# Two modulated layers: Hyena convolution with S5 scan, then differential attention

A Trainium2 kernel in Tile, and a series of changes to it. Each change is traced through the code, then its result is given.

The kernel normalises and modulates 512 token rows, projects them, runs a Hyena long convolution and a bidirectional S5 scan over eight channel tiles, and then a second layer with differential attention. Weights stream from DRAM through `wpool` and are split by `wchunk` into a high and a low float32r part, which PE multiplies into PSUM. In pool `pa` the S5 work is cut into 16 blocks: `s5_params(b)` builds the matrices `GT`, `O`, `e` and, for every odd `b`, the tile `T` by way of `d_k`, while `s5_scan(b)` consumes them. The generator `mod_steps` is stepped between these parts by `run(modq, 8)` and computes later modulation rows. Tile derives the semaphores and slot waits from the tile accesses, so a tag's `bufs` decides how far one part may run ahead of another.

## The inputs

The reference program's inputs, by name, type and shape:

~~~text
x: float32 [1, 256, 2048]
c: float32 [1, 2048]
ctx: float32 [1, 256, 2048]
c_ctx: float32 [2048]
mod_w: float32 [2, 2048, 6144]
mod_b: float32 [2, 6144]
norm_w: float32 [2, 2048]
ev_in_w: float32 [1, 2048, 6144]
ev_out_w: float32 [1, 2048, 2048]
hy_conv_w: float32 [1, 3, 3072]
hy_conv_b: float32 [1, 3072]
hy_w1: float32 [1, 33, 64]
hy_b1: float32 [1, 64]
hy_w2: float32 [1, 64, 64]
hy_b2: float32 [1, 64]
hy_w3: float32 [1, 64, 4096]
hy_b3: float32 [1, 4096]
hy_freq: float32 [1, 2, 64]
hy_skip: float32 [1, 2, 1024]
s5_a_re: float32 [1, 2, 64, 64]
s5_a_im: float32 [1, 2, 64, 64]
s5_log_dt: float32 [1, 2, 64]
s5_b_re: float32 [1, 2, 64, 64, 16]
s5_b_im: float32 [1, 2, 64, 64, 16]
s5_c_re: float32 [1, 2, 64, 16, 64]
s5_c_im: float32 [1, 2, 64, 16, 64]
s5_d: float32 [1, 1024]
s5_glu_w: float32 [1, 1024, 1024]
s5_glu_b: float32 [1, 1024]
od_in_w: float32 [1, 2048, 8192]
od_out_w: float32 [1, 2048, 2048]
da_q_norm: float32 [1, 64]
da_k_norm: float32 [1, 64]
da_lq1: float32 [1, 64]
da_lk1: float32 [1, 64]
da_lq2: float32 [1, 64]
da_lk2: float32 [1, 64]
da_subln: float32 [1, 128]
~~~

## The kernel

This version passes the check below. Parts that the changes do not touch are left out, as marked.

~~~python
import math
import numpy as np
import concourse.bass as bass
import concourse.tile as tile
from concourse import mybir
F32 = mybir.dt.float32
FR = mybir.dt.float32r
AF = mybir.ActivationFunctionType
OP = mybir.AluOpType
AX = mybir.AxisListType
PSUM = bass.MemoryType.PSUM
DRAM = bass.MemoryType.DRAM
EPS = 1e-6
PI2 = 2.0 * math.pi
CW = (6.28125, 0.0019350051879882812, 3.0199159819e-07)
MAGIC = 12582912.0
LAM_INIT = 0.8 - 0.6 * math.exp(-0.3)
COL = {}
_o = 0
for _n, _w in (("c", 32), ("nw", 32), ("mb", 96), ("cw", 72), ("cb", 24), ("skip", 16), ("glub", 8)):
    COL[_n] = (_o, _o + _w)
    _o += _w
NCOL = _o
def program(nc, tc, I, out, dbg=None):
    V, A, G, PE = nc.vector, nc.scalar, nc.gpsimd, nc.tensor
    SP = nc.sync
# ... lines 27 to 29 left out
    with es:
        const = es.enter_context(tc.tile_pool(name="const", bufs=1))
        dram = es.enter_context(tc.tile_pool(name="dram", bufs=1, space=DRAM))
        hpool = es.enter_context(tc.tile_pool(name="hpool", bufs=1))
        wpool = es.enter_context(tc.tile_pool(name="wpool", bufs=2))
        d_hs = dram.tile([8, 128, 2, 2, 2, 128], F32, name="d_hs")
        d_u = dram.tile([1024, 8, 64], F32, name="d_u")
        d_y = dram.tile([1024, 8, 64], F32, name="d_y")
        d_k = dram.tile([64, 16, 15, 16], F32, name="d_k")
        d_sg = dram.tile([8, 128, 512], F32, name="d_sg")
        d_hy = dram.tile([8, 128, 512], F32, name="d_hy")
        d_m = dram.tile([4, 2, 2048], F32, name="d_m")
        d_x1 = dram.tile([256, 2048], F32, name="d_x1")
        cst = const.tile([128, 11, 128], F32, name="cst")
        SP.dma_start(cst, I["cst"].rearrange("p (a b) -> p a b", a=11))
        col = const.tile([128, NCOL], F32, name="col")
# ... lines 46 to 49 left out
        ones = const.tile([128, 128], F32, name="ones")
        V.memset(ones, 1.0)
        def cc(n):
            return col[:, COL[n][0]:COL[n][1]]
        def rstd(pool, ss, n, w):
            m = pool.tile([128, w], F32, name="rs_m", tag="rs_m")
            V.tensor_scalar(m, ss, 1.0 / n, EPS, op0=OP.mult, op1=OP.add)
            s = pool.tile([128, w], F32, name="rs_s", tag="rs_s")
            A.activation(s, m, AF.Sqrt)
            r = pool.tile([128, w], F32, name="rs_r", tag="rs_r")
            V.reciprocal(r, s)
            for _ in range(2):
                t = pool.tile([128, w], F32, name="rs_t", tag="rs_t")
# ... lines 63 to 69 left out
        def wchunk(src):
            raw = wpool.tile([128, 1024], F32, name="wraw", tag="wraw", bufs=3)
            SP.dma_start(raw, src)
            hi = wpool.tile([128, 1024], FR, name="whi", tag="whi", bufs=3)
            A.activation(hi, raw, AF.Copy)
            lo = wpool.tile([128, 1024], FR, name="wlo", tag="wlo", bufs=2)
            wcount[0] += 1
            eng = G if share[0] and wcount[0] % share[0] == 0 else V
            eng.tensor_sub(lo, raw, hi.bitcast(F32))
            return hi, lo
        def expm1(x, t64):
            n = t64()
# ... lines 82 to 101 left out
            return p, e
        def split(hi, lo, x):
            A.activation(hi, x, AF.Copy)
            V.tensor_sub(lo, x, hi.bitcast(F32))
        def modulate(xs, kt, acol, scol, hi, lo, pool, pst, tts):
            n = 128 * len(tts)
            t0 = 128 * tts[0]
            pt = pst.tile([128, 512], F32, name="ptr", tag="ptr", bufs=2)
            for i, tt in enumerate(tts):
                PE.transpose(pt[:, i * 128:(i + 1) * 128], xs[tt][:, kt * 128:(kt + 1) * 128], ident)
            h = pool.tile([128, 512], F32, name="hfull", tag="hfull", bufs=2)
            for i in range(0, len(tts), 2):
                v = 1 if tts[i] < 2 else 0
                A.activation(h[:, i * 128:i * 128 + 256], pt[:, i * 128:i * 128 + 256], AF.Identity,
                             bias=scol[:, kt, v:v + 1], scale=acol[:, kt, v:v + 1])
            V.tensor_copy(hi[:, kt, t0:t0 + n], h[:, 0:n])
            V.tensor_sub(lo[:, kt, t0:t0 + n], h[:, 0:n], hi[:, kt, t0:t0 + n].bitcast(F32))
        sc = const.tile([128, 16, 32], F32, name="sc")
        V.memset(sc, 0.0)
        A.activation(sc[:, :, 0:2], cc("c").rearrange("p (k v) -> p k v", v=2), AF.Silu)
        def mod_block(b):
            layer, third = ((0, 2), (1, 0), (1, 1), (1, 2))[b // 4]
            return layer, third * 2048 + (b % 4) * 512, (1 if b >= 12 else 2)
        def mod_steps(lo, hi, pool, ps):
            for b in range(lo, hi):
                layer, c0, nv = mod_block(b)
                acc = [pool.tile([128, 512], F32, name="macc%d" % v, tag="macc%d" % v, bufs=1) for v in range(nv)]
                for kt in range(16):
                    raw = pool.tile([128, 512], F32, name="mraw", tag="mraw", bufs=2)
                    SP.dma_start(raw, I["mod_w"][layer, kt * 128:(kt + 1) * 128, c0:c0 + 512])
                    for v in range(nv):
                        if kt == 0:
                            V.tensor_scalar(acc[v], raw, sc[:, kt, v:v + 1], None, op0=OP.mult)
                        else:
                            V.scalar_tensor_tensor(acc[v], raw, sc[:, kt, v:v + 1], acc[v], op0=OP.mult, op1=OP.add)
                    if kt == 15:
                        p = ps()
                        for v in range(nv):
                            PE.matmul(p[32 * v:32 * v + 32, :], ones[:, 0:32], acc[v], start=True, stop=True, tile_position=(0, 32 * v))
                        for v in range(nv):
                            row = pool.tile([128, 512], F32, name="mrow", tag="mraw", bufs=2)[0:1, :]
                            SP.dma_start(row, I["mod_b"][layer:layer + 1, c0:c0 + 512])
                            V.tensor_add(row, row, p[32 * v:32 * v + 1, :])
                            SP.dma_start(d_m[b // 4, v:v + 1, (b % 4) * 512:(b % 4) * 512 + 512], row)
                    yield
        def run(gen, n):
            for _ in range(n):
                next(gen, None)
        h0 = [None, None]
        lbar = const.tile([128, 2, 64], F32, name="coef")
        PG = const.tile([128, 2, 64, 8], F32, name="PG")
        lam = const.tile([128, 2, 64], F32, name="lam")
        Q = const.tile([128, 6, 2, 64], F32, name="Q")
        R8 = const.tile([128, 64], F32, name="R8")
        psm = es.enter_context(tc.tile_pool(name="psm", bufs=1, space=PSUM))
        with tc.tile_pool(name="ini", bufs=1) as ini, tc.tile_pool(name="psi", bufs=1, space=PSUM) as psi:
            xs = []
            for tt in range(4):
                xt = ini.tile([128, 2048], F32, name="x%d" % tt)
                SP.dma_start(xt, (I["ctx"] if tt < 2 else I["x"])[(tt % 2) * 128:(tt % 2) * 128 + 128, :])
                xs.append(xt)
            sp = ini.tile([128, 3, 64], F32, name="s5p")
            SP.dma_start(sp, I["s5p"])
            for tt in range(4):
                ss = ini.tile([128, 1], F32, name="ss", tag="ss", bufs=2)
                sq = ini.tile([128, 2048], mybir.dt.bfloat16, name="sq", tag="sq", bufs=1)
# ... lines 168 to 170 left out
            modc = ini.tile([128, 2, 16, 2], F32, name="modc")
            acol = ini.tile([128, 16, 2], F32, name="acol")
            hi = hpool.tile([128, 16, 512], FR, name="hThi", tag="hi")
            lo = hpool.tile([128, 16, 512], FR, name="hTlo", tag="lo")
            h0 = (hi, lo)
            nch = 0
            for b in range(4):
                k4 = slice(4 * b, 4 * b + 4)
                for wh in range(2):
                    pg = psi.tile([128, 512], F32, name="pg", tag="pg", bufs=2)
                    for k2 in range(8):
                        ch = wpool.tile([128, 2, 512], F32, name="mch", tag=("wraw", "whi", "wlo", "wraw", "whi")[nch % 5], bufs=(3, 3, 2, 3, 3)[nch % 5])
                        nch += 1
                        SP.dma_start(ch, I["mod_w"][0, k2 * 256:(k2 + 1) * 256, wh * 2048 + b * 512:wh * 2048 + (b + 1) * 512]
                                     .rearrange("(a p) c -> p a c", p=128))
                        for a in range(2):
                            kt = 2 * k2 + a
                            r = kt % 4
                            PE.matmul(pg[32 * r:32 * r + 32, :], sc[:, kt, :], ch[:, a, :],
                                      start=(kt < 4), stop=(kt >= 12), tile_position=(0, 32 * r))
                    ms = ini.tile([128, 512], F32, name="ms", tag="ms", bufs=2)
                    V.tensor_copy(ms, pg)
                    pt = psi.tile([128, 512], F32, name="ptr", tag="ptr", bufs=2)
# ... lines 194 to 201 left out
                for kt in range(4 * b, 4 * b + 4):
                    modulate(xs, kt, acol, modc[:, 0], hi, lo, ini, psi, range(4))
            with tc.tile_pool(name="fil", bufs=1) as fil:
                w1 = fil.tile([33, 64], F32, name="fw1")
                A.dma_start(w1, I["hy_w1"])
                w2 = fil.tile([64, 64], F32, name="fw2")
                A.dma_start(w2, I["hy_w2"])
                feat = fil.tile([33, 256], F32, name="feat")
                A.dma_start(feat, I["feat"])
                fcol = fil.tile([64, 4], F32, name="fcol")
                A.dma_start(fcol, I["fcol"])
                def sin_layer(dst, pre, i):
                    fb = fil.tile([64, 1], F32, name="fb", tag="fb", bufs=2)
                    V.tensor_mul(fb, fcol[:, 2 * i:2 * i + 1], fcol[:, 2 * i + 1:2 * i + 2])
                    a = fil.tile([64, 256], F32, name="fa", tag="fa", bufs=1)
                    A.activation(a, pre, AF.Identity, bias=fb, scale=fcol[:, 2 * i + 1:2 * i + 2])
                    k = fil.tile([64, 256], F32, name="fk", tag="fk", bufs=1)
                    V.tensor_scalar(k, a, 1.0 / PI2, MAGIC, op0=OP.mult, op1=OP.add)
                    V.tensor_scalar(k, k, MAGIC, None, op0=OP.subtract)
                    for c in CW:
                        V.scalar_tensor_tensor(a, k, -c, a, op0=OP.mult, op1=OP.add)
                    V.tensor_scalar(a, a, math.pi, -math.pi, op0=OP.min, op1=OP.max)
                    A.activation(dst, a, AF.Sin)
                p1 = psi.tile([128, 512], F32, name="p3", tag="p3", bufs=1)[0:64, 0:256]
                PE.matmul(p1, w1, feat, start=True, stop=True)
                f1 = fil.tile([64, 256], F32, name="f1")
                sin_layer(f1, p1, 0)
                p2 = psi.tile([128, 512], F32, name="p3", tag="p3", bufs=1)[0:64, 0:256]
                PE.matmul(p2, w2, f1, start=True, stop=True)
                f2 = fil.tile([65, 256], F32, name="f2")
                V.memset(f2, 1.0)
                sin_layer(f2[0:64, :], p2, 1)
                for hf in range(2):
                    dec = fil.tile([128, 2, 512], F32, name="dec", tag="dec", bufs=1)
                    A.dma_start(dec, I["decay"][:, :, hf * 512:(hf + 1) * 512])
                    for o in range(2):
                        w3 = fil.tile([65, 2, 512], F32, name="fw3", tag="fw3", bufs=2)
                        A.dma_start(w3, I["w3b"].rearrange("k (o d c) -> k o d c", o=2, d=2)[:, o, :, hf * 512:(hf + 1) * 512])
                        ks = [[None, None], [None, None]]
                        l1 = fil.tile([128, 512], F32, name="l1", tag="l1", bufs=1)
                        for d in range(2):
                            for par in range(2):
                                p3 = psi.tile([128, 512], F32, name="p3", tag="p3", bufs=1)
                                PE.matmul(p3, f2[:, par::2], w3[:, d, :], start=True, stop=True)
                                kd = fil.tile([128, 512], F32, name="kd%d%d" % (d, par), tag="kd%d%d" % (d, par), bufs=1)
                                V.tensor_mul(kd, p3, dec[:, par, :])
                                if d == 1 and par == 0:
                                    V.memset(kd[0:1, :], 0.0)
# ... lines 250 to 252 left out
                                else:
                                    ab = fil.tile([128, 512], F32, name="ab", tag="ab", bufs=1)
                                    A.activation(ab, kd, AF.Abs)
                                    G.tensor_add(l1, l1, ab)
                        pl = psi.tile([128, 512], F32, name="p3", tag="p3", bufs=1)
                        PE.matmul(pl, ones, l1, start=True, stop=True)
                        rl = fil.tile([128, 512], F32, name="rl", tag="rl", bufs=1)
                        V.reciprocal(rl, pl)
                        sm, df = [], []
                        for par in range(2):
                            s_ = fil.tile([128, 512], F32, name="fs%d" % par, tag="fs%d" % par)
# ... lines 264 to 267 left out
                        hq = fil.tile([128, 4, 2, 2, 128], F32, name="hq", tag="hq")
                        for pm, (mo_c, mo_s) in enumerate(((cosO, sinO), (ncosO, nsinO))):
                            for ri, (me, mo, xx) in enumerate(((cosE, mo_c, sm), (sinE, mo_s, df))):
                                ph = psi.tile([128, 512], F32, name="ph", tag="ph", bufs=1)
# ... lines 272 to 275 left out
                        for q in range(4):
                            SP.dma_start(d_hs[hf * 4 + q, :, o], hq[:, q])
            with tc.tile_pool(name="s5i", bufs=1) as s5i:
                P8 = s5i.tile([128, 9, 2, 64], F32, name="P8")
                n_ = [0]
                def t64(w=64):
                    n_[0] += 1
                    return s5i.tile([128, w], F32, name="z%d" % n_[0], tag="z%d" % n_[0])
# ... lines 284 to 319 left out
                V.tensor_mul(P8[:, 1, 1, :], ez, s4)
                nr, m1, m2, ta, tb = t64(), t64(), t64(), t64(), t64()
                V.tensor_mul(nr, em, c4)
                V.tensor_add(nr, nr, cm)
# ... lines 324 to 328 left out
                for dst, (x, y), op in ((lbar[:, 0, :], (are, aim), OP.add), (lbar[:, 1, :], (aim, are), OP.subtract)):
                    if op == OP.add:
                        V.tensor_mul(ta, nr, are)
                        V.tensor_mul(tb, ni, aim)
                    else:
                        V.tensor_mul(ta, ni, are)
                        V.tensor_mul(tb, nr, aim)
                    V.tensor_tensor(ta, ta, tb, op=op)
                    V.tensor_mul(dst, ta, m2)
                tc1 = s5i.tile([128, 4, 2, 64], F32, name="tc1")
                tc2 = s5i.tile([128, 4, 2, 64], F32, name="tc2")
                def cmul(dst, a, b, n):
                    br = b[:, None, 0, :].to_broadcast([128, n, 64])
                    bi = b[:, None, 1, :].to_broadcast([128, n, 64])
                    for ri in range(2):
                        V.tensor_mul(tc1[:, 0:n, ri, :], a[:, :, ri, :], br)
                        V.tensor_mul(tc2[:, 0:n, ri, :], a[:, :, 1 - ri, :], bi)
                        V.tensor_tensor(dst[:, :, ri, :], tc1[:, 0:n, ri, :], tc2[:, 0:n, ri, :],
                                        op=(OP.subtract, OP.add)[ri])
# ... lines 348 to 350 left out
                uq = s5i.tile([128, 3, 2, 64], F32, name="uq")
# ... lines 352 to 356 left out
                for i in range(1, 6):
                    cmul(Q[:, i:i + 1], Q[:, i - 1:i], Q[:, i - 1], 1)
                V.tensor_mul(ta, ez, ez)
                V.tensor_mul(tb, ta, ta)
                V.tensor_mul(R8, tb, tb)
                for ri in range(2):
# ... lines 363 to 375 left out
        EW = I["ev_w"]
        def mm():
            return psm.tile([128, 512], F32, name="mm", tag="mm", bufs=2)
        def inproj(nt):
            ps = mm()
            for i in range(2):
                whi, wlo = wchunk(EW[nt, :, i * 1024:(i + 1) * 1024])
                for kt in range(8):
                    w = whi[:, kt * 128:(kt + 1) * 128]
                    PE.matmul(ps, w, hTh[:, 8 * i + kt, :], start=(i == 0 and kt == 0), stop=False)
                    PE.matmul(ps, w, hTl[:, 8 * i + kt, :], start=False, stop=False)
                for kt in range(8):
                    PE.matmul(ps, wlo[:, kt * 128:(kt + 1) * 128], hTh[:, 8 * i + kt, :], start=False, stop=(i == 1 and kt == 7))
            return ps
        with tc.tile_pool(name="pa", bufs=1) as pa, tc.tile_pool(name="psa", bufs=1, space=PSUM) as psa:
            Bst = pa.tile([128, 2, 4, 64], F32, name="Bst")
            G.memset(Bst, 0.0)
            def p5():
                return psa.tile([128, 4, 128], F32, name="s5", tag="s5", bufs=2)
            def t512(n, bufs=1):
                return pa.tile([128, 512], F32, name=n, tag=n, bufs=bufs)
            modq = mod_steps(0, 12, pa, lambda: psa.tile([128, 512], F32, name="pmod", tag="pmod", bufs=1))
            def s5_in(ct):
                ps = inproj(32 + ct)
                u = pa.tile([128, 8, 64], F32, name="ue", tag="cv0", bufs=2)
                A.activation(u, ps.rearrange("c (j l) -> c l j", l=8), AF.Copy)
                SP.dma_start(d_u[ct * 128:(ct + 1) * 128], u)
            def s5_gate(ct):
                ps = inproj(40 + ct)
                u = t512("cv0", 2)
                A.activation(u, ps, AF.Silu)
                SP.dma_start(d_sg[ct], u)
            P = {}
            def s5_load(ct):
                bc = pa.tile([128, 4, 8, 16], F32, name="bc", tag="bc", bufs=1)
                SP.dma_start(bc.rearrange("p a g c -> p (a g c)"), I["s5bc"][ct])
                ta = pa.tile([128, 2, 2, 144], F32, name="ta", tag="ta", bufs=1)
                P["ct", ct] = bc, ta
            def s5_inputs(ct):
                uT = pa.tile([128, 9, 64], F32, name="uT", tag="uT", bufs=2)
                for l in range(8):
                    SP.dma_start(uT[l * 16:(l + 1) * 16, 0:8, :],
                                 d_u[128 * ct:128 * ct + 128, l, :].rearrange("(g c) j -> c g j", c=16))
                G.memset(uT[:, 8, :], 0.0)
                ya = pa.tile([128, 8, 64], F32, name="ya", tag="ya", bufs=1)
                P["u", ct] = uT, ya
            def s5_params(b):
# ... lines 423 to 425 left out
                bc8, ta = P["ct", ct]
                bc = bc8[:, :, 4 * h:4 * h + 4, :]
                gs = slice(4 * b, 4 * b + 4)
                s1 = pa.tile([128, 2, 4, 16], F32, name="s1", tag="s1", bufs=1)
                s2 = pa.tile([128, 2, 4, 16], F32, name="s2", tag="s2", bufs=1)
                Bb = pa.tile([128, 2, 4, 16], F32, name="Bb", tag="Bb", bufs=1)
                Cl = pa.tile([128, 2, 4, 16], F32, name="Cl", tag="Cl", bufs=1)
                for dst, src, f in ((Bb, bc[:, 0:2], lbar), (Cl, bc[:, 2:4], lam)):
                    cf = [f[:, ri, gs].unsqueeze(1).unsqueeze(3).to_broadcast([128, 2, 4, 16]) for ri in range(2)]
                    V.tensor_mul(s1, src, cf[0])
# ... lines 436 to 438 left out
                Cn = pa.tile([128, 2, 4, 16], F32, name="Cn", tag="s1", bufs=1)
# ... lines 440 to 456 left out
                GT = []
                for ri in range(2):
                    gm = t512("gam")
                    outer(V, gm.rearrange("p (g l c) -> p g l c", g=4, l=8), Bb, PG, ri)
                    pt = p5()
                    for g in range(4):
                        PE.transpose(pt[:, g, :], gm[:, g * 128:(g + 1) * 128], ident)
                    gt = pa.tile([128, 4, 128], F32, name="GT%d" % ri, tag="GT%d" % ri, bufs=2)
                    A.activation(gt, pt, AF.Copy)
                    GT.append(gt)
                O = []
                for ri in range(2):
                    o = pa.tile([128, 4, 144], F32, name="O%d" % ri, tag="O%d" % ri, bufs=2)
                    outer(G, o[:, :, 0:128].rearrange("p g (l c) -> p g l c", l=8), (Cl, Cn)[ri], PG[:, :, :, ::-1], ri)
                    A.activation(o[:, :, 128:144], bc[:, 2 + ri], AF.Copy, scale=(1.0, -1.0)[ri])
                    O.append(o)
                pk = psa.tile([128, 512], F32, name="s5", tag="s5", bufs=2)
                pk = pk[:, 0:288].rearrange("p (g x) -> p g x", g=2)
                for g in range(4):
                    q = 64 * (g % 2)
                    for ri in range(2):
                        PE.matmul(pk[q:q + 64, g // 2, :], Bst[:, ri, g, :], O[ri][:, g, :], start=(ri == 0), stop=(ri == 1), tile_position=(0, q))
                A.activation(ta[:, h], pk, AF.Copy)
                dp = pa.tile([128, 2, 16], F32, name="dp", tag="dp", bufs=2)
                for q in range(2):
                    r = slice(64 * q + 32, 64 * q + 48)
                    SP.dma_start(dp[r], I["dpad"][:, 4 * b + q:4 * b + 4:2, :])
                    V.tensor_add(ta[r, h, :, 128:144], ta[r, h, :, 128:144], dp[r])
                e = pa.tile([128, 2, 4, 64], F32, name="e", tag="e", bufs=2)
                G.memset(e[:, 0, :, 0:1], 1.0)
# ... lines 487 to 489 left out
                for i in range(6):
# ... lines 491 to 495 left out
                    G.tensor_add(e[:, 1, :, n:2 * n], e1[:, 1, :, 0:n], e2[:, 1, :, 0:n])
                P[b] = GT, O, e
                if h == 1:
                    dk = d_k[8 * ct:8 * ct + 8].rearrange("(x q) c s e -> q c x s e", q=2)
                    for q in range(2):
                        for (r0, x0, x1, s0, s1_) in ((0, 0, 112, 8, 15), (16, 16, 128, 0, 7), (32, 128, 144, 7, 8)):
                            SP.dma_start(dk[q][:, :, s0:s1_].rearrange("c x s e -> c x (s e)"),
                                         ta[64 * q + r0:64 * q + r0 + 16].rearrange("c h x k -> c (h x) k")[:, :, x0:x1])
                    T = pa.tile([128, 8, 128], F32, name="T", tag="T", bufs=1)
                    P["T", ct] = T
                    for l in range(8):
                        SP.dma_start(T[l * 16:(l + 1) * 16], d_k[8 * ct:8 * ct + 8, :, 7 - l:15 - l, :].rearrange("g c s e -> c g (s e)"))
            def s5_scan(b):
                ct, h = divmod(b, 2)
                if h == 0:
                    s5_inputs(ct)
                uT, ya = P["u", ct]
                GT, O, e = P.pop(b)
                T = P["T", ct]
                gs = slice(4 * b, 4 * b + 4)
                W = pa.tile([128, 2, 4, 64], F32, name="W", tag="W", bufs=1)
                for ri in range(2):
                    pw = p5()
                    for g in range(4):
                        PE.matmul(pw[:, g, :], GT[ri][:, g, :], uT[:, 4 * h + g:4 * h + g + 2, :], start=True, stop=True)
                    A.activation(W[0:64, ri], pw[0:64, :, 0:64], AF.Copy)
                    for s_ in range(2):
                        A.activation(W[64:128, ri, :, 32 * s_:32 * s_ + 32],
                                     pw[64:128, :, 32 * s_:32 * s_ + 32][:, :, ::-1], AF.Copy)
                RR = pa.tile([128, 2, 4, 64], F32, name="RR", tag="RR", bufs=1)
                A.activation(RR, R8[:, gs].unsqueeze(1).unsqueeze(3).to_broadcast([128, 2, 4, 64]), AF.Copy)
                G.memset(RR[:, :, :, 0:1], 0.0)
                X = pa.tile([128, 2, 4, 64], F32, name="X", tag="gam", bufs=1)
                r1 = t512("vt1").rearrange("p (r g k) -> p r g k", r=2, g=4)
                r2 = t512("vt2").rearrange("p (r g k) -> p r g k", r=2, g=4)
                eb = [e[:, ri:ri + 1].to_broadcast([128, 2, 4, 64]) for ri in range(2)]
                G.memset(X[:, :, :, 0:1], 0.0)
                V.tensor_mul(r1[:, :, :, 1:64], W[:, :, :, 0:63], eb[0][:, :, :, 1:64])
                V.tensor_mul(r2[:, :, :, 1:64], W[:, ::-1, :, 0:63], eb[1][:, :, :, 1:64])
                V.tensor_sub(X[:, 0, :, 1:64], r1[:, 0, :, 1:64], r2[:, 0, :, 1:64])
                V.tensor_add(X[:, 1, :, 1:64], r1[:, 1, :, 1:64], r2[:, 1, :, 1:64])
                Xs = pa.tile([128, 2, 4, 64], F32, name="Xs", tag="W", bufs=1)
                fl = lambda a: a.rearrange("p r g k -> p (r g k)")
                V.tensor_tensor_scan(fl(Xs), fl(RR), fl(X), 0.0, op0=OP.mult, op1=OP.add)
                r1 = t512("vt1").rearrange("p (r g k) -> p r g k", r=2, g=4)
                r2 = t512("vt2").rearrange("p (r g k) -> p r g k", r=2, g=4)
                V.tensor_mul(r1, Xs, eb[0])
                V.tensor_mul(r2, Xs[:, ::-1], eb[1])
                S = pa.tile([128, 576], F32, name="S", tag="S", bufs=1)
                G.memset(S[:, 512:576], 0.0)
                for ri in range(2):
                    op = (OP.add, OP.subtract)[ri]
                    sv = S[:, ri * 256:(ri + 1) * 256]
                    V.tensor_tensor(sv[0:64], r1[0:64, ri].rearrange("p g k -> p (g k)"), r2[0:64, ri].rearrange("p g k -> p (g k)"), op=op)
                    rv = lambda a: a.rearrange("p g (s k) -> p (g s) k", s=2)
                    V.tensor_tensor(sv[64:128].rearrange("p (x k) -> p x k", k=32)[:, :, ::-1], rv(r1[64:128, ri]), rv(r2[64:128, ri]), op=op)
                py = p5()
                for g in range(4):
                    PE.matmul(py[:, g, :], O[1][:, g, 0:128], S[:, 256 + g * 64:384 + g * 64], start=True, stop=False)
                    PE.matmul(py[:, g, :], O[0][:, g, 0:128], S[:, g * 64:128 + g * 64], start=False, stop=False)
                    PE.matmul(py[:, g, :], T[:, 4 * h + g, :], uT[:, 4 * h + g:4 * h + g + 2, :], start=False, stop=True)
                A.activation(ya[:, 4 * h:4 * h + 4], py[:, :, 0:64], AF.Copy)
                if h == 1:
                    for l in range(8):
                        SP.dma_start(d_y[128 * ct:128 * ct + 128, l, :].rearrange("(g c) j -> c g j", c=16), ya[l * 16:(l + 1) * 16])
            def big():
                return pa.tile([128, 1024], F32, name="big", tag="big", bufs=3)
# ... lines 563 to 579 left out
            def hyena(ct, cv, hg):
                hs = pa.tile([128, 2, 2, 2, 128], F32, name="hs", tag="hs", bufs=1)
                SP.dma_start(hs.rearrange("p o m r c -> p (o m r c)"), d_hs[ct].rearrange("p o m r c -> p (o m r c)"))
                y = cv[0]
                for o in range(2):
                    pu = psa.tile([128, 2, 2, 128], F32, name="pu", tag="pu", bufs=1)
                    yv = y.rearrange("c (s t q) -> c s t q", s=2, q=2)
                    for par in range(2):
                        for s_ in range(2):
                            PE.transpose(pu[:, par, s_, :], yv[:, s_, :, par], ident)
                    U = pa.tile([128, 2, 256], F32, name="U", tag="U", bufs=1)
                    A.activation(U, pu.rearrange("p q s c -> p q (s c)"), AF.Copy)
                    pf = [psa.tile([128, 2, 256], F32, name="pf%d" % i, tag="pf%d" % i, bufs=1) for i in range(2)]
                    for i, (mc, ms) in enumerate(((cosE, sinE), (cosO, sinO))):
# ... lines 594 to 609 left out
                    z = big().rearrange("p (r m n) -> p r m n", r=2, m=2)
                    f3 = lambda a: a.rearrange("p m r s c -> p m r (s c)")
                    V.tensor_add(z[:, 0], f3(x)[:, :, 0], f3(x)[:, :, 1])
                    V.tensor_sub(z[:, 1], f3(yy)[:, :, 0], f3(yy)[:, :, 1])
# ... lines 614 to 616 left out
                    pi = psa.tile([128, 2, 2, 128], F32, name="pi", tag="pu", bufs=1)
                    for par, (mc, ms) in enumerate(((icE, isE), (icO, isO))):
                        for s_ in range(2):
                            PE.matmul(pi[:, par, s_, :], eo[:, par, 0, s_ * 128:(s_ + 1) * 128], mc, start=True, stop=False)
                            PE.matmul(pi[:, par, s_, :], eo[:, par, 1, s_ * 128:(s_ + 1) * 128], ms, start=False, stop=True)
                    t = y
                    V.scalar_tensor_tensor(t.rearrange("c (n q) -> c n q", q=2), y.rearrange("c (n q) -> c n q", q=2),
                                           cc("skip")[:, o * 8 + ct:o * 8 + ct + 1],
                                           pi.rearrange("c q s n -> c (s n) q"), op0=OP.mult, op1=OP.add)
                    V.tensor_mul(t, t, cv[o + 1])
                    y = t
                V.tensor_mul(y, y, hg)
                SP.dma_start(d_hy[ct], y)
            for ct in range(8):
                s5_in(ct)
                run(modq, 8)
            s5_params(0)
            s5_params(1)
            for ct in range(8):
# ... lines 636 to 641 left out
                if ct < 7:
                    s5_params(2 * ct + 3)
                run(modq, 8)
            for ct in range(8):
                s5_gate(ct)
                run(modq, 8)
        if "hy" in dbg:
            SP.dma_start(dbg["hy"], d_hy)
# ... lines 650 to 652 left out
        def project(W, nb, xh, xl, tts, pool):
            ps = [mm() if i < 2 else pool.tile([128, 512], F32, name="mm2", tag="mm2", bufs=2) for i in range(len(tts))]
            for kc in range(8):
                whi, wlo = wchunk(W[nb, kc])
                for p, tt in zip(ps, tts):
                    sl = slice(tt * 128, (tt + 1) * 128)
                    for k in range(2):
                        kt = 2 * kc + k
                        w = whi[:, k * 512:(k + 1) * 512]
                        PE.matmul(p, xh[:, kt, sl], w, start=(kt == 0), stop=False)
                        PE.matmul(p, xl[:, kt, sl], w, start=False, stop=False)
                    for k in range(2):
                        kt = 2 * kc + k
                        PE.matmul(p, xh[:, kt, sl], wlo[:, k * 512:(k + 1) * 512], start=False, stop=(kt == 15))
            return ps
        with tc.tile_pool(name="pc", bufs=1) as pc, tc.tile_pool(name="psc", bufs=1, space=PSUM) as psc:
            def t512(n, bufs=1):
                return pc.tile([128, 512], F32, name=n, tag=n, bufs=bufs)
            gh = [pc.tile([128, 4, 512], FR, name="gh%d" % i, tag="xg%d" % i) for i in range(2)]
            gl = [pc.tile([128, 4, 512], FR, name="gl%d" % i, tag="xg%d" % (2 + i)) for i in range(2)]
            mh = hpool.tile([128, 16, 512], FR, name="mixhi", tag="hi")
            ml = hpool.tile([128, 16, 512], FR, name="mixlo", tag="lo")
# ... lines 675 to 683 left out
            for ct in range(8):
                whi, wlo = wchunk(I["glu_w"][ct])
                ps = mm()
                for kt in range(8):
                    w = whi[:, kt * 128:(kt + 1) * 128]
                    PE.matmul(ps, w, gh[kt // 4][:, kt % 4, :], start=(kt == 0), stop=False)
                    PE.matmul(ps, w, gl[kt // 4][:, kt % 4, :], start=False, stop=False)
                for kt in range(8):
                    PE.matmul(ps, wlo[:, kt * 128:(kt + 1) * 128], gh[kt // 4][:, kt % 4, :], start=False, stop=(kt == 7))
                sg = t512("sg", 2)
                A.activation(sg, ps, AF.Sigmoid, bias=cc("glub")[:, ct:ct + 1])
# ... lines 695 to 706 left out
            modq = mod_steps(12, 16, pc, lambda: psc.tile([128, 512], F32, name="ptr", tag="ptr", bufs=2))
            mcol = pc.tile([128, 2, 16, 2], F32, name="mcol")
# ... lines 709 to 711 left out
            acol = pc.tile([128, 16, 2], F32, name="acol1")
            V.scalar_tensor_tensor(acol, mcol[:, 1], 1.0, cc("nw")[:, 16:32].unsqueeze(2).to_broadcast([128, 16, 2]),
                                   op0=OP.add, op1=OP.mult)
            x1 = [pc.tile([128, 2048], F32, name="x1_%d" % tt, tag="xg%d" % tt) for tt in range(4)]
            ssq = pc.tile([128, 4, 4], F32, name="ssq")
            def residual(nb, tt, ps):
# ... lines 718 to 732 left out
                sq = pc.tile([128, 512], mybir.dt.bfloat16, name="sq", tag="sq", bufs=1)
                A.activation(sq, o, AF.Square, accum_out=ssq[:, tt, nb:nb + 1])
            for nb in range(3):
                ps = project(I["eo_w"], nb, mh, ml, range(4), psc)
                for tt in range(4):
                    residual(nb, tt, ps[tt])
                run(modq, 22)
            for half in range(2):
                tts = (2 * half, 2 * half + 1)
# ... lines 742 to 744 left out
            if True:
                ss = pc.tile([128, 4], F32, name="ss", tag="ss", bufs=1)
                hh = hpool.tile([128, 16, 512], FR, name="h1hi", tag="hi")
                hl = hpool.tile([128, 16, 512], FR, name="h1lo", tag="lo")
# ... lines 749 to 761 left out
        with tc.tile_pool(name="pe", bufs=1) as pe, tc.tile_pool(name="pse", bufs=1, space=PSUM) as pse:
            def t512(n, bufs=1):
                return pe.tile([128, 512], F32, name=n, tag=n, bufs=bufs)
            nrm = pe.tile([128, 4, 64], F32, name="nrm")
            SP.dma_start(nrm.rearrange("p a b -> p (a b)"), I["qknorm"].to_broadcast([128, 256]))
            rope = pe.tile([128, 2, 2, 64], F32, name="rope")
            SP.dma_start(rope.rearrange("p a b c -> p (a b c)"), I["rope"])
            sub = pe.tile([128, 128], F32, name="sub")
            SP.dma_start(sub, I["subln"].to_broadcast([128, 128]))
            V.tensor_scalar(sub, sub, 1.0 - LAM_INIT, None, op0=OP.mult)
            tab = pe.tile([128, 2, 2, 2, 64], F32, name="tab")
# ... lines 773 to 775 left out
            lq = pe.tile([128, 4, 64], F32, name="lq")
            SP.dma_start(lq.rearrange("p a b -> p (a b)"), I["lqk"].to_broadcast([128, 256]))
            lp = pe.tile([128, 2, 64], F32, name="lp")
            V.tensor_mul(lp, lq[:, 0:2], lq[:, 2:4])
            ls = pe.tile([128, 2], F32, name="ls")
# ... lines 781 to 783 left out
            def t2():
                n1[0] += 1
                return pe.tile([128, 2], F32, name="l%d" % n1[0])
            _, le = expm1(ls, t2)
            nlam = pe.tile([128, 1], F32, name="nlam")
            V.tensor_sub(nlam, le[:, 1:2], le[:, 0:1])
            V.tensor_scalar(nlam, nlam, LAM_INIT, None, op0=OP.subtract)
            QZ = []
            for i in range(2):
                qz = pe.tile([128, 2, 256], F32, name="QZ%d" % i)
                G.memset(qz, 0.0)
                QZ.append(qz)
            on = [pe.tile([128, 2048], F32, name="on%d" % i) for i in range(2)]
            def pt4():
                return pse.tile([128, 512], F32, name="pt", tag="pt", bufs=2)
            OW = I["od_w"]
            with tc.tile_pool(name="pk", bufs=1) as pk_:
                def tk(n, bufs=1):
                    return pk_.tile([128, 512], F32, name=n, tag=n, bufs=bufs)
                def qk(ps, w, tt, dst):
                    raw = tk("raw", 2)
                    A.activation(raw, ps, AF.Copy)
                    sq = pk_.tile([128, 512], F32, name="sqk", tag="sqk", bufs=1)
                    A.activation(sq, ps, AF.Square)
                    ss = pk_.tile([128, 8], F32, name="ssk", tag="ssk", bufs=2)
# ... lines 809 to 824 left out
                def attend(h, hb, K, Q, Vv):
# ... lines 826 to 829 left out
                    KT = tk("KT", 2)
# ... lines 831 to 837 left out
                    for t in range(2):
                        P, sm = [], pk_.tile([128, 2], F32, name="sm", tag="sm", bufs=2)
                        for m in range(2):
                            ps = pse.tile([128, 512], F32, name="sc", tag="sc", bufs=1)
                            PE.matmul(ps, qz[:, m, t * 128:(t + 1) * 128], KT, start=True, stop=True)
                            mx = pk_.tile([128, 1], F32, name="mx", tag="mx", bufs=2)
# ... lines 844 to 855 left out
                        WT = tk("WT", 2)
                        A.activation(WT, pw, AF.Copy)
                        po = pse.tile([128, 512], F32, name="po", tag="po", bufs=1)[:, 0:128]
                        for kt in range(4):
                            PE.matmul(po, WT[:, kt * 128:(kt + 1) * 128], Vv[kt][:, hs], start=(kt == 0), stop=(kt == 3))
                        ss = pk_.tile([128, 1], F32, name="sso", tag="sso", bufs=2)
                        sq = pk_.tile([128, 128], F32, name="sqo", tag="sqo", bufs=1)
# ... lines 863 to 865 left out
                for hb in range(4):
                    K = [tk("K%d" % t) for t in range(4)]
                    Q = [tk("Q%d" % t) for t in range(2)]
# ... lines 869 to 890 left out
            with tc.tile_pool(name="po", bufs=1) as po_:
                def to(n, bufs=1):
                    return po_.tile([128, 512], F32, name=n, tag=n, bufs=bufs)
                oh = po_.tile([128, 16, 256], FR, name="oh")
                ol = po_.tile([128, 16, 256], FR, name="ol")
# ... lines 896 to 923 left out
def host(inputs):
    f = {k: np.asarray(v) for k, v in inputs.items()}
    c = np.ascontiguousarray
    D = {}
    D["x"], D["ctx"] = f["x"][0], f["ctx"][0]
    D["mod_w"] = f["mod_w"]
    def cols(a):
        return a.reshape(-1, 128).T
    t = np.arange(128)
    th = 2 * np.pi * (np.arange(128) + 0.5) / 512
    te, to = 2 * t, 2 * t + 1
    cst = np.zeros((128, 11, 128))
# ... lines 936 to 953 left out
    D["ev_w"] = f["ev_in_w"][0].reshape(16, 128, 48, 128).transpose(2, 1, 0, 3).reshape(48, 128, 2048)
    bc = np.stack([f["s5_b_re"][0].transpose(0, 2, 1, 3), f["s5_b_im"][0].transpose(0, 2, 1, 3),
                   f["s5_c_re"][0].transpose(0, 3, 1, 2), f["s5_c_im"][0].transpose(0, 3, 1, 2)], 2)
    D["s5bc"] = bc.reshape(128, 4, 8, 8, 16).transpose(2, 0, 1, 3, 4).reshape(8, 128, 512)
# ... lines 958 to 961 left out
    def nat(w, n):
        return w.reshape(8, 2, 128, n, 512).transpose(3, 0, 2, 1, 4).reshape(n, 8, 128, 1024)
# ... lines 964 to 995 left out
    def dp(a):
        return a[0].transpose(0, 2, 1).reshape(128, 64)
# ... lines 998 to 1000 left out
def kernel(**inputs):
    import concourse.bacc as _bacc
    from concourse.bass_utils import run_bass_kernel_spmd as _run
    nc = _bacc.Bacc("TRN2", target_bir_lowering=False, num_devices=1)
    arrays = host(inputs)
    I = {k: nc.dram_tensor("in_" + k, a.shape, mybir.dt.from_np(a.dtype), kind="ExternalInput").ap() for k, a in arrays.items()}
    out = nc.dram_tensor("out", (256, 2048), F32, kind="ExternalOutput").ap()
    with tile.TileContext(nc) as tc:
        program(nc, tc, I, out)
    r = _run(nc, [{"in_" + k: a for k, a in arrays.items()}], core_ids=[0])
    return r.results[0]["out"].reshape(1, 256, 2048)
~~~

## The check

Each version is built for the chip and then run in the instruction-level simulator with its race detector on. The run must end, and the outputs must be finite and agree with the reference within bounds. A version can fail by a data race (a PSUM bank conflict among them), a semaphore race, a deadlock, NaN or inf, wrong values, a read of memory that it has not written, or a refusal by the build. The simulator fills memory that was never written with NaN and refuses most reads of bytes that still belong to an earlier tile. Tile gives a tile its slot at its first write; tiles of one tag take their slots in the order in which the code first writes them, while other ready work may be reordered; a deadlock over slots is found when the kernel is built.

## Change 1, to the kernel above

~~~diff
--- before.py
+++ after.py
@@ -203,13 +203,13 @@
                     modulate(xs, kt, acol, modc[:, 0], hi, lo, ini, psi, range(4))
             with tc.tile_pool(name="fil", bufs=1) as fil:
                 w1 = fil.tile([33, 64], F32, name="fw1")
-                A.dma_start(w1, I["hy_w1"])
+                SP.dma_start(w1, I["hy_w1"])
                 w2 = fil.tile([64, 64], F32, name="fw2")
-                A.dma_start(w2, I["hy_w2"])
+                SP.dma_start(w2, I["hy_w2"])
                 feat = fil.tile([33, 256], F32, name="feat")
-                A.dma_start(feat, I["feat"])
+                SP.dma_start(feat, I["feat"])
                 fcol = fil.tile([64, 4], F32, name="fcol")
-                A.dma_start(fcol, I["fcol"])
+                SP.dma_start(fcol, I["fcol"])
                 def sin_layer(dst, pre, i):
                     fb = fil.tile([64, 1], F32, name="fb", tag="fb", bufs=2)
                     V.tensor_mul(fb, fcol[:, 2 * i:2 * i + 1], fcol[:, 2 * i + 1:2 * i + 2])
@@ -233,10 +233,10 @@
                 sin_layer(f2[0:64, :], p2, 1)
                 for hf in range(2):
                     dec = fil.tile([128, 2, 512], F32, name="dec", tag="dec", bufs=1)
-                    A.dma_start(dec, I["decay"][:, :, hf * 512:(hf + 1) * 512])
+                    SP.dma_start(dec, I["decay"][:, :, hf * 512:(hf + 1) * 512])
                     for o in range(2):
                         w3 = fil.tile([65, 2, 512], F32, name="fw3", tag="fw3", bufs=2)
-                        A.dma_start(w3, I["w3b"].rearrange("k (o d c) -> k o d c", o=2, d=2)[:, o, :, hf * 512:(hf + 1) * 512])
+                        SP.dma_start(w3, I["w3b"].rearrange("k (o d c) -> k o d c", o=2, d=2)[:, o, :, hf * 512:(hf + 1) * 512])
                         ks = [[None, None], [None, None]]
                         l1 = fil.tile([128, 512], F32, name="l1", tag="l1", bufs=1)
                         for d in range(2):
@@ -394,7 +394,7 @@
                 return psa.tile([128, 4, 128], F32, name="s5", tag="s5", bufs=2)
             def t512(n, bufs=1):
                 return pa.tile([128, 512], F32, name=n, tag=n, bufs=bufs)
-            modq = mod_steps(0, 12, pa, lambda: psa.tile([128, 512], F32, name="pmod", tag="pmod", bufs=1))
+            modq = mod_steps(0, 12, pa, lambda: p5().rearrange("p a b -> p (a b)"))
             def s5_in(ct):
                 ps = inproj(32 + ct)
                 u = pa.tile([128, 8, 64], F32, name="ue", tag="cv0", bufs=2)
@@ -614,7 +614,7 @@
                     eo = big().rearrange("p (q r n) -> p q r n", q=2, r=2)
                     V.tensor_add(eo[:, 0], z[:, :, 0], z[:, :, 1])
                     V.tensor_sub(eo[:, 1], z[:, :, 0], z[:, :, 1])
-                    pi = psa.tile([128, 2, 2, 128], F32, name="pi", tag="pu", bufs=1)
+                    pi = psa.tile([128, 2, 2, 128], F32, name="pi", tag="pi", bufs=1)
                     for par, (mc, ms) in enumerate(((icE, isE), (icO, isO))):
                         for s_ in range(2):
                             PE.matmul(pi[:, par, s_, :], eo[:, par, 0, s_ * 128:(s_ + 1) * 128], mc, start=True, stop=False)
~~~

The change moves the filter loads from `A.dma_start` to `SP.dma_start`, draws the `mod_steps` tile in `psa` from `p5()` instead of tag `pmod`, and gives `pi` its own tag. Two things are to be checked: whether each `s5` slot is released in time for the next first write of that tag, and whether the tags of `psm` and `psa` together fit the eight PSUM banks.

`mod_steps(0, 12, ...)` calls `ps()` only when `kt == 15`. Its 12 blocks of 16 steps are spread over 24 calls of `run(modq, 8)`, so every second call asks for one `s5` tile. Two matmuls write it, in partitions 0–31 and 32–63, and two `V.tensor_add(row, row, p[32 * v:32 * v + 1, :])` read it, all before the `yield`. These need `acc[v]` and slots of `mraw`, which earlier instructions of the generator feed and free. `pt`, `pk`, `pw` and `py` are likewise copied out by `A.activation` before the next `p5()` call. The slots that those copies write to are unchanged, and the added tile waits for nothing later in the tag, so its slot returns.

`psm` holds `mm` with 2 slots. In the version it starts from, `psa` holds `s5` with 2 and `pmod`, `pu`, `pf0`, `pf1` with 1 each. Every tile is 512 fp32 per partition, one 2 KiB bank: 2 + 6 = 8, which the PSUM page of the Trainium skill gives as the total. `pmod` goes and `pi` comes, so the sum stays 8.

The moved loads keep their tiles, and their consumers still wait for completion.

Verdict: it passes the check.

Result: the version passed the check.

## Change 2, on top of change 1

This one passes the check and is taken as given; some later changes start from it.

~~~diff
--- before.py
+++ after.py
@@ -410,7 +410,8 @@
                 bc = pa.tile([128, 4, 8, 16], F32, name="bc", tag="bc", bufs=1)
                 SP.dma_start(bc.rearrange("p a g c -> p (a g c)"), I["s5bc"][ct])
                 ta = pa.tile([128, 2, 2, 144], F32, name="ta", tag="ta", bufs=1)
-                P["ct", ct] = bc, ta
+                T = pa.tile([128, 8, 128], F32, name="T", tag="T", bufs=1)
+                P["ct", ct] = bc, ta, T
             def s5_inputs(ct):
                 uT = pa.tile([128, 9, 64], F32, name="uT", tag="uT", bufs=2)
                 for l in range(8):
@@ -423,7 +424,7 @@
                 ct, h = divmod(b, 2)
                 if h == 0:
                     s5_load(ct)
-                bc8, ta = P["ct", ct]
+                bc8, ta, T = P["ct", ct]
                 bc = bc8[:, :, 4 * h:4 * h + 4, :]
                 gs = slice(4 * b, 4 * b + 4)
                 s1 = pa.tile([128, 2, 4, 16], F32, name="s1", tag="s1", bufs=1)
~~~

## Change 3, on top of change 2

~~~diff
--- before.py
+++ after.py
@@ -502,8 +502,6 @@
                         for (r0, x0, x1, s0, s1_) in ((0, 0, 112, 8, 15), (16, 16, 128, 0, 7), (32, 128, 144, 7, 8)):
                             SP.dma_start(dk[q][:, :, s0:s1_].rearrange("c x s e -> c x (s e)"),
                                          ta[64 * q + r0:64 * q + r0 + 16].rearrange("c h x k -> c (h x) k")[:, :, x0:x1])
-                    T = pa.tile([128, 8, 128], F32, name="T", tag="T", bufs=1)
-                    P["T", ct] = T
                     for l in range(8):
                         SP.dma_start(T[l * 16:(l + 1) * 16], d_k[8 * ct:8 * ct + 8, :, 7 - l:15 - l, :].rearrange("g c s e -> c g (s e)"))
             def s5_scan(b):
@@ -512,7 +510,7 @@
                     s5_inputs(ct)
                 uT, ya = P["u", ct]
                 GT, O, e = P.pop(b)
-                T = P["T", ct]
+                T = P["ct", ct][2]
                 gs = slice(4 * b, 4 * b + 4)
                 W = pa.tile([128, 2, 4, 64], F32, name="W", tag="W", bufs=1)
                 for ri in range(2):
~~~

The change removes the tile `T` created in `s5_params`, so the loads from `d_k` fill the one from `s5_load`, which `s5_scan` takes from `P["ct", ct][2]`. Two things are to be checked: whether each `s5_scan` reads the same `T` its `ct`'s loads filled, and whether the first write of the next `T` follows the last read of the previous one.

`s5_load(ct)` runs once per `ct`, under `if h == 0` in `s5_params(2 * ct)`, and stores `P["ct", ct] = bc, ta, T`. `s5_params(2 * ct + 1)` unpacks that same entry, and its `h == 1` branch issues eight loads of 16 partitions each, filling all 128. `divmod(b, 2)` gives both scans of a pair the same `ct`, and `P.pop(b)` removes only key `b`, so both take this tile. In the version it starts from, the key `("T", ct)` was set directly before those loads, so every scan call already stood behind them; the calls are not moved.

Tag `T` has one slot. The `pa.tile` call now stands one block earlier, but a tile takes its slot at its first write, which is still the `l = 0` load under `h == 1`. There is one tile per `ct`, created and first written in the order 0 to 7. Its readers are eight matmuls with `T[:, 4 * h + g, :]`, four per scan, and none needs the next `T`. The first load for `ct + 1`, in `s5_params(2 * ct + 3)`, waits until these accesses have released the slot.

Verdict: it passes the check.

Result: the version passed the check.

## Change 4, on top of change 1

~~~diff
--- before.py
+++ after.py
@@ -461,7 +461,7 @@
                     pt = p5()
                     for g in range(4):
                         PE.transpose(pt[:, g, :], gm[:, g * 128:(g + 1) * 128], ident)
-                    gt = pa.tile([128, 4, 128], F32, name="GT%d" % ri, tag="GT%d" % ri, bufs=2)
+                    gt = pa.tile([128, 4, 128], F32, name="GT%d" % ri, tag="GT%d" % ri, bufs=1)
                     A.activation(gt, pt, AF.Copy)
                     GT.append(gt)
                 O = []
~~~

The change reduces `GT0` and `GT1` in `s5_params` from two slots per tag to one. Two things are to be checked: whether the copies into the `GT` tiles of `s5_params(1)` can get their slots given when `s5_scan(0)` reads those of block 0, and whether the two `s5` PSUM slots that `pt`, `pk` and `pw` share can always be released in code order.

`GT0` and `GT1` now have one slot each, and `s5_params(0)` takes both with `A.activation(gt, pt, AF.Copy)`. The matmuls `PE.matmul(pw[:, g, :], GT[ri][:, g, :], ...)` of `s5_scan(0)` read them. `s5_params(1)` is called directly after `s5_params(0)`. `s5_scan(0)` comes after both, because it reads `P["T", 0]`, which only the `h == 1` branch of `s5_params(1)` sets. Both `gt` copies of block 1 therefore wait for the `pw` matmuls of block 0.

Tag `s5` has two slots. In block 1 the `pt` of `ri = 0` takes one and the `pt` of `ri = 1` takes the other. Each is released by its copy into `gt`, and neither copy has a destination slot, so 2 of 2 stay held. Next in the tag's order stands `pk` of block 1, and behind it `pw` of `s5_scan(0)`.

The circle closes: the `GT` slots wait for `pw`, `pw` waits for an `s5` slot, both `s5` slots wait for the `gt` copies of block 1, and those wait for the `GT` slots.

Verdict: it deadlocks.

Result: the version deadlocked.

~~~text
DeadlockException: Deadlock detected!
Tile e_2725 (needed by I-2726, InstMemset from kernel.py::486) is waiting for a slot of tag 'e' (without tag= or offset=, a tile's tag is its name) of pool 'pa' (bufs=2); all of that tag's slots are held by e_2096, e_2197.
Tile S_2788 (needed by I-2789, InstMemset from kernel.py::545) is waiting for a slot of tag 'S' (without tag= or offset=, a tile's tag is its name) of pool 'pa' (bufs=1); all of that tag's slots are held by S_2630.
Tile RR_2771 (needed by I-2772, InstActivation from kernel.py::526) is waiting for a slot of tag 'RR' (without tag= or offset=, a tile's tag is its name) of pool 'pa' (bufs=1); all of that tag's slots are held by RR_2613.
[cut]
~~~

## Change 5, on top of change 2

~~~diff
--- before.py
+++ after.py
@@ -72,7 +72,7 @@
             SP.dma_start(raw, src)
             hi = wpool.tile([128, 1024], FR, name="whi", tag="whi", bufs=3)
             A.activation(hi, raw, AF.Copy)
-            lo = wpool.tile([128, 1024], FR, name="wlo", tag="wlo", bufs=2)
+            lo = wpool.tile([128, 1024], FR, name="wlo", tag="wlo", bufs=3)
             wcount[0] += 1
             eng = G if share[0] and wcount[0] % share[0] == 0 else V
             eng.tensor_sub(lo, raw, hi.bitcast(F32))
@@ -179,7 +179,7 @@
                 for wh in range(2):
                     pg = psi.tile([128, 512], F32, name="pg", tag="pg", bufs=2)
                     for k2 in range(8):
-                        ch = wpool.tile([128, 2, 512], F32, name="mch", tag=("wraw", "whi", "wlo", "wraw", "whi")[nch % 5], bufs=(3, 3, 2, 3, 3)[nch % 5])
+                        ch = wpool.tile([128, 2, 512], F32, name="mch", tag=("wraw", "whi", "wlo")[nch % 3], bufs=3)
                         nch += 1
                         SP.dma_start(ch, I["mod_w"][0, k2 * 256:(k2 + 1) * 256, wh * 2048 + b * 512:wh * 2048 + (b + 1) * 512]
                                      .rearrange("(a p) c -> p a c", p=128))
@@ -462,7 +462,7 @@
                     pt = p5()
                     for g in range(4):
                         PE.transpose(pt[:, g, :], gm[:, g * 128:(g + 1) * 128], ident)
-                    gt = pa.tile([128, 4, 128], F32, name="GT%d" % ri, tag="GT%d" % ri, bufs=2)
+                    gt = pa.tile([128, 4, 128], F32, name="GT%d" % ri, tag="GT%d" % ri, bufs=1)
                     A.activation(gt, pt, AF.Copy)
                     GT.append(gt)
                 O = []
~~~

The change gives `wlo` a third slot, cycles the `mch` chunks over three tags of three slots each, and reduces `GT0` and `GT1` to one slot each. Two things are to be checked: whether `wpool` with the larger `wlo` fits in SBUF beside every pool open with it, and whether each `GT` slot can be released by `s5_scan` before a later `s5_params` must write it.

A `wlo` slot is 1024 elements of 4 bytes, so the third one adds 4 KiB per partition to `wpool`. `GT0` and `GT1` are 2 KiB per slot, so `pa` gives 4 KiB back and the sum of the two pools is unchanged. The `mch` tiles are also 4 KiB, and their `bufs=3` agrees with all three tags. A shortage beside another pool would itself be a refusal and could not undo what follows.

`s5_params(0)` fills the only slots of `GT0` and `GT1`, which the `pw` matmuls of `s5_scan(0)` read. `s5_params(1)` follows at once, while `s5_scan(0)` stands behind it, since it needs the `P["T", 0]` set there. In block 1 the two `pt` tiles take both slots of tag `s5`. Each waits to be emptied by `A.activation(gt, pt, AF.Copy)`, whose `gt` has no slot. `pk` of block 1 is next for `s5`, and `pw` of block 0 is behind it.

So `GT` waits for `pw`, `pw` for `s5`, `s5` for the `gt` copies, and these for `GT`: nothing in the circle can move.

Verdict: it deadlocks.

Result: the version deadlocked.

~~~text
DeadlockException: Deadlock detected!
Tile e_2727 (needed by I-2728, InstMemset from kernel.py::487) is waiting for a slot of tag 'e' (without tag= or offset=, a tile's tag is its name) of pool 'pa' (bufs=2); all of that tag's slots are held by e_2097, e_2198.
Tile S_2790 (needed by I-2791, InstMemset from kernel.py::546) is waiting for a slot of tag 'S' (without tag= or offset=, a tile's tag is its name) of pool 'pa' (bufs=1); all of that tag's slots are held by S_2631.
Tile RR_2773 (needed by I-2774, InstActivation from kernel.py::527) is waiting for a slot of tag 'RR' (without tag= or offset=, a tile's tag is its name) of pool 'pa' (bufs=1); all of that tag's slots are held by RR_2614.
[cut]
~~~
